# Regrouping the PE value matmuls of the NSA loop so that a group's four key tiles run together

A Trainium2 kernel in raw Bass, reviewed for correctness before it was run.

## The reference

~~~python
import jax
import jax.numpy as jnp
from jax import lax
import numpy as np
D_MODEL = 1024
BATCH = 1
SEQ = 512
DEPTH = 1
HEAD_DIM = 64
NSA_HEADS = 6
NSA_KV_HEADS = 2
NSA_GROUP = NSA_HEADS // NSA_KV_HEADS
CMP_BLOCK = 32
CMP_STRIDE = 16
CMP_HIDDEN = 256
SLC_BLOCK = 64
SLC_TOPN = 8
WIN = 512
NSA_QB = 64
FORCE_SCORE = 1e9
DIL_PAIRS = ((128, 1), (512, 4), (2048, 16))
DIL_HPG = 2
DIL_HEADS = DIL_HPG * len(DIL_PAIRS)
DIL_QB = 128
HG_HEADS = 4
HG_DIM = 64
HG_CHUNK = 64
LB_TINY = 1e-30
D_FF = 4 * D_MODEL
PLE_DIM = 256
EPS = 1e-6
NEG = -1e30
NSA_Q_W = NSA_HEADS * HEAD_DIM
NSA_KV_W = NSA_KV_HEADS * HEAD_DIM
DIL_W = DIL_HEADS * HEAD_DIM
HG_W = HG_HEADS * HG_DIM
IN_WIDTHS = (NSA_Q_W,) + (NSA_KV_W,) * 6 + (3 * NSA_HEADS,) + (DIL_W,) * 3 + (HG_W,) * 4
IN_TOTAL = sum(IN_WIDTHS)
MIX_W = NSA_Q_W + DIL_W + HG_W
kernel_name = 'hybrid_nsa_dilated_hgrn2_parallel'
def _rmsnorm(x, g):
    xf = x.astype(jnp.float32)
    y = xf * lax.rsqrt(jnp.mean(xf * xf, axis=-1, keepdims=True) + EPS)
    return (y * g.astype(jnp.float32)).astype(x.dtype)
def _softmax_masked(s, mask):
    s = jnp.where(mask, s, NEG)
    m = jnp.max(s, axis=-1, keepdims=True)
    e = jnp.where(mask, jnp.exp(s - m), 0.0)
    den = jnp.maximum(jnp.sum(e, axis=-1, keepdims=True), 1e-30)
    return e / den, (m + jnp.log(den))[..., 0]
def _alibi_slopes():
    n = NSA_HEADS + DIL_HEADS
    s = 2.0 ** (-8.0 * np.arange(1, n + 1) / n)
    quads = s.reshape(-1, 4)
    nsa = quads[:, 2:].reshape(-1)
    dil = quads[:, :2].reshape(-1)
    return jnp.asarray(nsa, jnp.float32), jnp.asarray(dil, jnp.float32)
def _compress(x, pos, w1, w2):
    B, Hk, S, Dh = x.shape
    n_cmp = (S - CMP_BLOCK) // CMP_STRIDE + 1
    idx = np.arange(n_cmp)[:, None] * CMP_STRIDE + np.arange(CMP_BLOCK)[None, :]
    blocks = jnp.take(x, jnp.asarray(idx.reshape(-1)), axis=2).reshape(B, Hk, n_cmp, CMP_BLOCK, Dh) + pos
    flat = blocks.reshape(B, Hk, n_cmp, CMP_BLOCK * Dh)
    return jax.nn.silu(flat @ w1) @ w2
def _nsa(q, kc, vc, ks, vs, kw, vw, gate_logits, cmp_pos, cmp_w1, cmp_w2, slopes):
    f32 = jnp.float32
    B, S, _ = q.shape
    dt = q.dtype
    qh = q.reshape(B, S, NSA_KV_HEADS, NSA_GROUP, HEAD_DIM).transpose(0, 2, 3, 1, 4) * (HEAD_DIM ** -0.5)
    def kvh(t):
        return t.reshape(B, S, NSA_KV_HEADS, HEAD_DIM).transpose(0, 2, 1, 3)
    gates = jax.nn.sigmoid(gate_logits.astype(f32)).reshape(B, S, NSA_KV_HEADS, NSA_GROUP, 3).transpose(0, 2, 3, 1, 4)
    k_cmp = _compress(kvh(kc), cmp_pos[0], cmp_w1[0], cmp_w2[0])
    v_cmp = _compress(kvh(vc), cmp_pos[1], cmp_w1[1], cmp_w2[1])
    n_cmp = k_cmp.shape[2]
    n_slc = S // SLC_BLOCK
    k_top = min(SLC_TOPN, n_slc)
    cmp_start = np.arange(n_cmp) * CMP_STRIDE
    cmp_end = jnp.asarray(cmp_start + CMP_BLOCK - 1)
    cmp_ctr = jnp.asarray(cmp_start + 0.5 * (CMP_BLOCK - 1), f32)
    slc_start = np.arange(n_slc) * SLC_BLOCK
    overlap = jnp.asarray(((cmp_start[:, None] < slc_start[None, :] + SLC_BLOCK)
                           & (cmp_start[:, None] + CMP_BLOCK > slc_start[None, :])).astype(np.float32))
    ks_blk = kvh(ks).reshape(B, NSA_KV_HEADS, n_slc, SLC_BLOCK, HEAD_DIM)
    vs_blk = kvh(vs).reshape(B, NSA_KV_HEADS, n_slc, SLC_BLOCK, HEAD_DIM)
    kw_pad = jnp.pad(kvh(kw), ((0, 0), (0, 0), (WIN, 0), (0, 0)))
    vw_pad = jnp.pad(kvh(vw), ((0, 0), (0, 0), (WIN, 0), (0, 0)))
    sl = slopes.reshape(1, NSA_KV_HEADS, NSA_GROUP, 1, 1)
    b_idx = jnp.arange(B)[:, None, None, None]
    h_idx = jnp.arange(NSA_KV_HEADS)[None, :, None, None]
    blk_ids = jnp.arange(n_slc)
    def block(i):
        q0 = i * NSA_QB
        t = q0 + jnp.arange(NSA_QB)
        tf = t.astype(f32)
        qi = lax.dynamic_slice_in_dim(qh, q0, NSA_QB, axis=3)
        gi = lax.dynamic_slice_in_dim(gates, q0, NSA_QB, axis=3)
        s_c = jnp.einsum('bkgqd,bknd->bkgqn', qi, k_cmp).astype(f32) - sl * jnp.abs(tf[:, None] - cmp_ctr[None, :])
        p_c, _ = _softmax_masked(s_c, cmp_end[None, :] <= t[:, None])
        o_c = jnp.einsum('bkgqn,bknd->bkgqd', p_c.astype(dt), v_cmp)
        imp = jnp.einsum('bkgqn,nm->bkqm', p_c, overlap)
        cur = (t // SLC_BLOCK)[:, None]
        forced = (blk_ids[None, :] == 0) | (blk_ids[None, :] == cur) | (blk_ids[None, :] == cur - 1)
        valid = blk_ids[None, :] <= cur
        score = jnp.where(valid, jnp.where(forced, FORCE_SCORE, imp), -FORCE_SCORE)
        top_s, top_i = lax.top_k(score, k_top)
        k_sel = ks_blk[b_idx, h_idx, top_i]
        v_sel = vs_blk[b_idx, h_idx, top_i]
        pos = top_i[..., None] * SLC_BLOCK + jnp.arange(SLC_BLOCK)
        m_s = (top_s >= 0)[..., None] & (pos <= t[:, None, None])
        dist = tf[:, None, None] - pos.astype(f32)
        s_s = jnp.einsum('bkgqd,bkqjld->bkgqjl', qi, k_sel).astype(f32) - sl[..., None] * dist[:, :, None]
        shp = s_s.shape
        p_s, _ = _softmax_masked(s_s.reshape(shp[0], shp[1], shp[2], shp[3], -1),
                                 m_s.reshape(shp[0], shp[1], 1, shp[3], -1))
        o_s = jnp.einsum('bkgqjl,bkqjld->bkgqd', p_s.reshape(shp).astype(dt), v_sel)
        kwi = lax.dynamic_slice_in_dim(kw_pad, q0, NSA_QB + WIN, axis=2)
        vwi = lax.dynamic_slice_in_dim(vw_pad, q0, NSA_QB + WIN, axis=2)
        kp = q0 - WIN + jnp.arange(NSA_QB + WIN)
        rel = t[:, None] - kp[None, :]
        m_w = (kp[None, :] >= 0) & (rel >= 0) & (rel < WIN)
        s_w = jnp.einsum('bkgqd,bknd->bkgqn', qi, kwi).astype(f32) - sl * rel.astype(f32)
        p_w, _ = _softmax_masked(s_w, m_w)
        o_w = jnp.einsum('bkgqn,bknd->bkgqd', p_w.astype(dt), vwi)
        o = gi[..., 0:1] * o_c + gi[..., 1:2] * o_s + gi[..., 2:3] * o_w
        return o.astype(dt)
    out = lax.map(block, jnp.arange(S // NSA_QB))
    return out.transpose(1, 0, 4, 2, 3, 5).reshape(B, S, NSA_Q_W)
def _dilated(q, k, v, slopes):
    f32 = jnp.float32
    B, S, _ = q.shape
    dt = q.dtype
    def heads(t):
        return t.reshape(B, S, DIL_HEADS, HEAD_DIM).transpose(0, 2, 1, 3)
    qh = heads(q) * (HEAD_DIM ** -0.5)
    kh = heads(k)
    vh = heads(v)
    groups = []
    for g, (w, d) in enumerate(DIL_PAIRS):
        hs = slice(g * DIL_HPG, (g + 1) * DIL_HPG)
        groups.append((qh[:, hs], kh[:, hs], vh[:, hs], slopes[hs], w, d))
    def block(i):
        q0 = i * DIL_QB
        t = q0 + jnp.arange(DIL_QB)
        outs, lses = [], []
        for qg, kg, vg, sg, w, d in groups:
            n_keys = w // d + 1
            dist = jnp.arange(n_keys) * d
            pos = t[:, None] - dist[None, :]
            idx = jnp.maximum(pos, 0).reshape(-1)
            qi = lax.dynamic_slice_in_dim(qg, q0, DIL_QB, axis=2)
            ki = jnp.take(kg, idx, axis=2).reshape(B, DIL_HPG, DIL_QB, n_keys, HEAD_DIM)
            vi = jnp.take(vg, idx, axis=2).reshape(B, DIL_HPG, DIL_QB, n_keys, HEAD_DIM)
            s = jnp.einsum('bhqd,bhqjd->bhqj', qi, ki).astype(f32) - sg[None, :, None, None] * dist.astype(f32)
            p, lse = _softmax_masked(s, pos >= 0)
            outs.append(jnp.einsum('bhqj,bhqjd->bhqd', p.astype(dt), vi))
            lses.append(lse)
        alpha = jax.nn.softmax(jnp.stack(lses), axis=0)
        return jnp.concatenate([outs[g] * alpha[g][..., None].astype(dt) for g in range(len(outs))], axis=1)
    out = lax.map(block, jnp.arange(S // DIL_QB))
    return out.transpose(1, 0, 3, 2, 4).reshape(B, S, DIL_W)
def _hgrn2(q, f_logit, inp, g, lb):
    f32 = jnp.float32
    B, S, _ = q.shape
    dt = q.dtype
    def heads(t):
        return t.astype(f32).reshape(B, S, HG_HEADS, HG_DIM).transpose(0, 2, 1, 3)
    qh, flh, vh = heads(q), heads(f_logit), heads(inp)
    lbh = lb.astype(f32).reshape(1, HG_HEADS, 1, HG_DIM)
    log_f = jnp.logaddexp(jnp.log(lbh + LB_TINY), jnp.log1p(-lbh) + jax.nn.log_sigmoid(flh))
    kh = -jnp.expm1(log_f)
    nc = S // HG_CHUNK
    def chunks(t):
        return t.reshape(B, HG_HEADS, nc, HG_CHUNK, HG_DIM).transpose(2, 0, 1, 3, 4)
    ar = jnp.arange(HG_CHUNK)
    causal = (ar[:, None] >= ar[None, :])[:, :, None]
    def step(state, xs):
        qc, kc, vc, lfc = xs
        b = jnp.cumsum(lfc, axis=2)
        diff = jnp.where(causal, b[:, :, :, None, :] - b[:, :, None, :, :], 0.0)
        decay = jnp.where(causal, jnp.exp(diff), 0.0)
        a = jnp.einsum('bhtd,bhsd,bhtsd->bhts', qc, kc, decay)
        o = jnp.einsum('bhts,bhse->bhte', a, vc) + jnp.einsum('bhtd,bhde->bhte', qc * jnp.exp(b), state)
        b_last = b[:, :, -1:, :]
        new_state = jnp.exp(b_last[:, :, 0, :])[..., None] * state + jnp.einsum('bhsd,bhse->bhde', kc * jnp.exp(b_last - b), vc)
        return new_state, o
    s0 = jnp.zeros((B, HG_HEADS, HG_DIM, HG_DIM), f32)
    _, o = lax.scan(step, s0, (chunks(qh), chunks(kh), chunks(vh), chunks(log_f)))
    o = o.transpose(1, 2, 0, 3, 4).reshape(B, HG_HEADS, S, HG_DIM)
    o = o * lax.rsqrt(jnp.mean(o * o, axis=-1, keepdims=True) + EPS)
    o = o.transpose(0, 2, 1, 3).reshape(B, S, HG_W) * jax.nn.silu(g.astype(f32))
    return o.astype(dt)
def setup_inputs(seed: int = 0) -> dict:
    key = jax.random.key(seed)
    ks = jax.random.split(key, 18)
    f32 = jnp.float32
    def nrm(k, shape, fan_in):
        return jax.random.normal(k, shape, f32) * (fan_in ** -0.5)
    def gain(k, shape):
        return 1.0 + 0.05 * jax.random.normal(k, shape, f32)
    return {
        'x': jax.random.normal(ks[0], (BATCH, SEQ, D_MODEL), f32),
        'p': jax.random.normal(ks[1], (DEPTH, BATCH, SEQ, PLE_DIM), f32),
        'w_in': nrm(ks[2], (DEPTH, D_MODEL, IN_TOTAL), D_MODEL),
        'w_out': nrm(ks[3], (DEPTH, MIX_W, D_MODEL), MIX_W),
        'cmp_pos': 0.02 * jax.random.normal(ks[4], (DEPTH, 2, CMP_BLOCK, HEAD_DIM), f32),
        'cmp_w1': nrm(ks[5], (DEPTH, 2, CMP_BLOCK * HEAD_DIM, CMP_HIDDEN), CMP_BLOCK * HEAD_DIM),
        'cmp_w2': nrm(ks[6], (DEPTH, 2, CMP_HIDDEN, HEAD_DIM), CMP_HIDDEN),
        'hg_lb': 0.1 * jax.random.normal(ks[7], (DEPTH, HG_W), f32),
        'g_pre_mix': gain(ks[8], (DEPTH, D_MODEL)),
        'g_post_mix': gain(ks[9], (DEPTH, D_MODEL)),
        'g_pre_mlp': gain(ks[10], (DEPTH, D_MODEL)),
        'g_post_mlp': gain(ks[11], (DEPTH, D_MODEL)),
        'w_up': nrm(ks[12], (DEPTH, D_MODEL, D_FF), D_MODEL),
        'w_down': nrm(ks[13], (DEPTH, D_FF, D_MODEL), D_FF),
        'g_ple': gain(ks[14], (DEPTH, D_MODEL)),
        'w_ple_gate': nrm(ks[15], (DEPTH, D_MODEL, D_MODEL), D_MODEL),
        'w_ple_proj': nrm(ks[16], (DEPTH, PLE_DIM, D_MODEL), PLE_DIM),
    }
def reference(x, p, w_in, w_out, cmp_pos, cmp_w1, cmp_w2, hg_lb, g_pre_mix, g_post_mix,
              g_pre_mlp, g_post_mlp, w_up, w_down, g_ple, w_ple_gate, w_ple_proj):
    nsa_slopes, dil_slopes = _alibi_slopes()
    sm = jax.nn.softmax(hg_lb.astype(jnp.float32), axis=0)
    lower_bounds = jnp.maximum(jnp.cumsum(sm, axis=0) - sm[0:1], 0.0)
    split_pts = [int(v) for v in np.cumsum(IN_WIDTHS)[:-1]]
    h = x
    for l in range(DEPTH):
        hn = _rmsnorm(h, g_pre_mix[l])
        proj = hn @ w_in[l]
        (nq, nkc, nvc, nks, nvs, nkw, nvw, ngate, dq, dk, dv, hq, hf, hi, hg) = jnp.split(proj, split_pts, axis=-1)
        o_nsa = _nsa(nq, nkc, nvc, nks, nvs, nkw, nvw, ngate, cmp_pos[l], cmp_w1[l], cmp_w2[l], nsa_slopes)
        o_dil = _dilated(dq, dk, dv, dil_slopes)
        o_hg = _hgrn2(hq, hf, hi, hg, lower_bounds[l])
        mix = jnp.concatenate([o_nsa, o_dil, o_hg], axis=-1) @ w_out[l]
        h = h + _rmsnorm(mix, g_post_mix[l])
        hn = _rmsnorm(h, g_pre_mlp[l])
        u = jnp.square(jax.nn.relu(hn @ w_up[l]))
        h = h + _rmsnorm(u @ w_down[l], g_post_mlp[l])
        gate = jax.nn.sigmoid(_rmsnorm(h, g_ple[l]) @ w_ple_gate[l])
        h = h + (p[l] @ w_ple_proj[l]) * gate
    return h
_drawn_inputs = setup_inputs
def setup_inputs(seed=0):
    import zlib
    import numpy as np
    out = dict(_drawn_inputs(seed))
    spreads = {}
    factors = {'cmp_pos': 6.727, 'g_ple': 23.925}
    for name, (base, spread) in spreads.items():
        noise = np.random.default_rng([zlib.crc32(name.encode()), seed]).standard_normal(out[name].shape)
        drawn = base * np.exp(spread * noise) if base else spread * noise
        out[name] = jnp.asarray(drawn.astype(out[name].dtype))
    for name, factor in factors.items():
        out[name] = (out[name] * factor).astype(out[name].dtype)
    return out
~~~

## The kernel before

This version passed the check below.

Parts that the change does not touch are left out, as marked.

~~~python
import concourse.bass as bass
from concourse import mybir
from contextlib import ExitStack
import numpy as np
P = 128
SEQ, DM, DFF, PLE = 512, 1024, 4096, 256
TT = SEQ // P
KT = DM // P
HD = 64
NH, NKV, NG = 6, 2, 3
CB, CS, NC, NCP = 32, 16, 31, 32
DIL = 4
MIX_ORDER = (0, 1, 2, 6, 7, 3, 4, 5)
PAN = 2048
EPS = 1e-6
NEG = -1e30
X_SPLIT = -40.0
LOG_TINY = float(np.log(1e-30))
N_IN = 18
G_PT = N_IN - 1
G_PLE = G_PT + 1
G_OUT = G_PLE + 1
G_MLP = G_OUT + 4
EIGHTHS, PAIRED = 8, 3
SKIP = 8 * PAIRED + 2
D_GATE = G_MLP + 4 * EIGHTHS
G_GATE = D_GATE - SKIP
N_PANELS = D_GATE + 4
C_NQ, C_KC, C_KS, C_VS, C_KW, C_VW, C_GT = 0, 384, 640, 768, 896, 1024, 1152
C_DQ, C_DK, C_DV, C_HQ, C_HF, C_HI, C_HG = 1170, 1554, 1938, 2322, 2578, 2834, 3090
# ... lines 31 to 33 left out
TB_NSA = TB_D12 + 2 * 2 * D12W
TB_CMP = TB_NSA + NH * SEQ
TB_RST = TB_CMP + NKV * TT * NG * NCP
TB_W = TB_RST + SEQ
SRD = 3
LEVELS = (2, 4, 8, 16, 32, 64)
HGC = 64
# ... lines 41 to 76 left out
def build(nc, xn, xt, wst, gpre, gvec, gpost, pos, w2, ctab, lmask, eye, out):
    fp32, f32r, i32 = mybir.dt.float32, mybir.dt.float32r, mybir.dt.int32
    ALU, ACT, AX = mybir.AluOpType, mybir.ActivationFunctionType, mybir.AxisListType
    ctx = ExitStack()
    with ctx:
        def sb(name, shape, dt):
            return ctx.enter_context(nc.sbuf_tensor(name, shape, dt))
        def sem(name):
            return ctx.enter_context(nc.semaphore(name))
# ... lines 86 to 92 left out
        AW = 27304
        arena = sb("arena", [P, AW], fp32)
        PB = [ctx.enter_context(nc.psum_tensor(f"bank{i}", [P, 512], fp32)) for i in range(8)]
# ... lines 96 to 105 left out
        T = view(aT, 11 * SEQ).rearrange("p (j t) -> p j t", t=SEQ)
        Q0, KS, KW, DQ0, DK0 = 0, 3, 4, 5, 8
        V = view(take(5 * SEQ), 5 * SEQ).rearrange("p (v j e) -> p v j e", v=5, e=P)
        VS, VW, DV0 = 0, 1, 2
        HG = view(take(1024), 1024).rearrange("p (j t) -> p j t", j=2)
# ... lines 111 to 116 left out
        HQ = view(aX, 1024).rearrange("p (j t) -> p j t", j=2)
        HF = view(aX + 1024, 1024).rearrange("p (j t) -> p j t", j=2)
        HI = view(aX + 2048, 1024).rearrange("p (i c) -> p i c", i=TT)
        tA, tB, tC, tD = (view(aX + 3072 + 1024 * n, 1024) for n in range(4))
        AD = view(aX + 7168, 1024).rearrange("p (h n t) -> p h n t", h=2, t=HGC)
        KKT = tC.rearrange("p (i c) -> p i c", i=TT)
        ST = tD.rearrange("p (j e c) -> p j e c", j=2, c=8)
        DX = HF
        SQ, RS = tA.rearrange("p (j t) -> p j t", j=2), tC.rearrange("p (j t) -> p j t", j=2)
        PT = view(aX, 8192).rearrange("p (a k j t) -> p a k j t", a=2, k=NKV, j=TT)
        SR = view(aX + 8192, SRD * NKV * SEQ).rearrange("p (a n) -> p a n", a=SRD * NKV)
        halves = view(aX + 8192, 2 * NC)
        CSR = view(aX + 7168, 1024).rearrange("p (k t) -> p k t", k=NKV)
        PCT = HG.rearrange("p j t -> p (j t)").rearrange("p (k t) -> p k t", k=NKV)
        VN = HG.rearrange("p j t -> p (j t)").rearrange("p (t v e) -> p t v e", t=TT, v=2)
        DPT = view(aX, 4096).rearrange("p (h i n) -> p h i n", h=2, i=TT)
        XT = view(aX, 4096).rearrange("p (k t) -> p k t", t=SEQ)
        XN = view(aT, 4096).rearrange("p (i n) -> p i n", i=TT)
# ... lines 135 to 138 left out
        KCV = view(aC, 1024).rearrange("p (b t) -> p b t", b=2)
        KD = view(aC + 1024, 1024).rearrange("p (b a u) -> p b a u", b=2, a=2)
        CT = view(aC, 1984).rearrange("p (b m k n) -> p b m k n", b=2, m=16, k=NKV)
        CTF = view(aC, 1984).rearrange("p (b m c) -> p b m c", b=2, m=16)
        CTS = [u[:, :, :].rearrange("p a t -> p (a t)")[:, 0:16 * 124].rearrange("p (m s c) -> p m s c", s=2, c=2 * NC)
               for u in (Uhi, Ulo)]
        CA = view(aC + 2048, 1024).rearrange("p (b k u) -> p b k u", b=2, k=NKV)
        GS = view(aC, 1024)
        CHN = view(aC + 1536, 512).rearrange("p (b j) -> p b j", b=2)
        CHS = view(aC + 2048, 248)
        PC = view(aC + 2048, 768)
        CHa = aC + 2816
        CH = view(CHa, 248).rearrange("p (b j n) -> p b j n", b=2, j=2)
# ... lines 152 to 154 left out
        PR = view(TB_NSA, 4096).rearrange("p (i n) -> p i n", i=TT)
        assert TB_NSA + 4096 <= TB_W
        at[0] = TB_W
        H = view(take(4096), 4096).rearrange("p (i n) -> p i n", i=TT)
        Y = view(take(4096), 4096).rearrange("p (i n) -> p i n", i=TT)
        EX = view(take(3072), 3072).rearrange("p (m j n) -> p m j n", m=3, j=2)
        aU = take(4096)
        aR = take(3 * PAN)
        U = view(aU, 4096).rearrange("p (k t) -> p k t", t=SEQ)
        TMP = view(0, 1024).rearrange("p (k t) -> p k t", k=4)
        ACC = {1: Y[:, 0:2, 0:512], 3: Y[:, 0:2, 512:1024], 2: Y[:, 2:4, 0:512], 6: Y[:, 2:4, 512:1024],
               4: EX[:, 0], 5: EX[:, 1], 7: EX[:, 2]}
        SLOT = [raw[:, 0, :], raw[:, 1, :]] + [view(aR + PAN * n, PAN) for n in range(3)]
# ... lines 168 to 170 left out
        LATE_AT = (2, 3, 4, 0)
        YG = view(aR, 4096).rearrange("p (i n) -> p i n", i=TT)
# ... lines 173 to 188 left out
        R = tab[:, TB_RST:TB_RST + SEQ]
# ... lines 190 to 354 left out
        BANK = (0, 1, 2, 3, 0, 1, 2, 3, 0, 1, 2, 3, 1, 2, 3, 0, 1, 2, 3, 1, 0, 2)
# ... lines 356 to 361 left out
        SPREAD = panel_jobs[14] + panel_jobs[16] + panel_jobs[17]
        H_JOB = [n for n, j in enumerate(jobs) if j[1] == "H"]
        H_PANELS = range(6, 14)
        NARROW = (*H_PANELS, G_PT)
# ... lines 366 to 376 left out
        def last_plain(n):
            return max(m for m in range(n) if not scaled(m))
        jobs_by = [sum(1 for j in jobs if j[0] <= g) for g in range(N_IN)]
        LEVEL_AT = {g: g - 2 for g in range(2, 9)}
        STATE = 7
        steps = [("scale0",), ("split", 1), ("norm0",)]
        for g in range(14):
            steps.append(("gemm", g))
            if g == 2:
                steps.append(("level_start",))
            if g == 2:
                steps.append(("split", g + 2))
            if g in LEVEL_AT:
                steps.append(("level_mm", LEVEL_AT[g]))
            if g == 8:
                steps.append(("state_turn",))
            if g == 9:
                steps.append(("state_mm",))
            if g == 10:
                steps.append(("hg_values",))
            if g == 0:
                steps.append(("decay_clip",))
                steps.append(("split", 2))
            if g == 3:
                steps.append(("cmp_im2col",))
            if g == 4:
                steps.append(("cmp_split",))
            if 0 < g < 13 and g != 2:
                steps.append(("split", g + 2))
            if g == 11:
                steps.append(("hg_norm",))
            if g == 0:
                steps.append(("decay",))
            if g in LEVEL_AT and LEVEL_AT[g] + 2 <= 6:
                steps.append(("level", LEVEL_AT[g] + 2))
            if g == 5:
                steps.append(("gates",))
            if g == 7:
                steps.append(("state_decay",))
        steps += [("hidden_gate",), ("nsa",)]
        PAIRS = (3, 14)
        def last_use(g):
            if g in PAIRS:
                return half_done, PAIRS.index(g) + 1
            if g < G_PT:
                return job_done, jobs_by[g]
            if g < G_OUT:
                return y_mm, 8
            if g < G_MLP:
                c = g - G_OUT
                return (half_done, 3 + c // 2) if c % 2 == 0 else (y_mm, 8 + 2 * c + 2)
            if g < G_GATE:
                c = g - G_MLP
                return ((dn_mm, 4), (dn_mm, 8), (f_mm, 8 * PAIRED + 6), (f_mm, 8 * PAIRED + 8))[c]
            c = g - G_GATE
            return (half_done, 5 + c // 2) if c % 2 == 0 else (gt_mm, 2 * c + 2)
        def level_pairs(lev):
            return tC if lev % 2 else tD
        def level_banks(lev):
            return (PB[4], PB[5]) if lev % 2 == 0 else (PB[6], PB[7])
        QUAD = ((0, 0), (1, 1), (0, 1), (1, 0))
        units = [(g, b, i) for g in range(NG) for b in range(2) for i in (3, 0, 2, 1)]
        NU, N_ROWS = len(units), NKV * len(units)
        NA = NU + TT
        TRB, OB, FB = (4, 5), 6, 7
        V_STEPS = (4,) * 8
        T_FROM = 8
        P_FROM = 20
        C_SCORES, C_TURN = 3, 11
        SPLIT_AT = {0: 15, 6: 16, 9: 17, 17: G_PLE}
        OUT_FIRST = (3, 0, 1, 2)
        HALVED = (1, 3, 4, 5, 15, 16, 17, G_PLE)
        PRODUCTS = ((3, 0), (3, 1), (0, 0), (0, 1), (1, 0), (1, 1), (2, 0), (2, 1))
        def products_at(u):
            return [u - P_FROM] if 0 <= u - P_FROM < len(PRODUCTS) else []
        def tile_of(u):
            return units[u][2] if u < NU else u - NU
        V_JOBS, T_JOBS = panel_jobs[14], panel_jobs[16] + panel_jobs[17]
        v_steps = [(n, k) for n in V_JOBS for k in range(KT)]
        fill_of = [v_steps[sum(V_STEPS[:u]):sum(V_STEPS[:u + 1])] for u in range(NU)]
        for m, n in enumerate(T_JOBS):
            for q in range(4):
                fill_of[T_FROM + 4 * m + q] = [(n, 2 * q), (n, 2 * q + 1)]
        def spread_ended(u):
            return [n for n, k in fill_of[u] if k == KT - 1] if u < NU else []
        def pieces(u):
            if NU + 2 <= u < NA:
                return [(5, 2 * (u - NU - 2)), (5, 2 * (u - NU - 2) + 1)]
            n = u - 6
            return [(n // TT, n % TT)] if 0 <= n < 5 * TT else []
        QB = PB[4:] + PB[:4]
        DOB = (0, 1, 2)
        ENDS = [(n % TT, slice(n // TT * 512, (n // TT + 1) * 512), QB[n][:, :]) for n in range(7)]
        ENDS += [(3, slice(512 + 256 * a, 768 + 256 * a), QB[(7, 0)[a]][:, 0:256]) for a in range(2)]
        ORDER = (3, 6, 2, 1, 5, 4, 7)
        SUMS = (6, 2, 1, 5, 7)
        uses = []
        for q in range(PAIRED):
            p = q - 1
            uses += [(q, "u0")] + [(p, 5)] * (q > 0) + [(q, "u1")] + [(p, 4)] * (q > 0) + [(q, "u2")]
            uses += [(p, 7)] * (q > 0) + [(q, "u3"), (q, 3), (q, 6), (q, 2), (q, 1)]
        uses += [(PAIRED, "u0"), (PAIRED - 1, 5), (PAIRED, "u1"), (PAIRED - 1, 4), (PAIRED - 1, 7)]
        USE = {key: n for n, key in enumerate(uses)}
        IN_HALVES = [(q, name) for q, name in uses if name in (6, 2, 1) or name == "u0" and q]
        M_AT = {(q, i): 7 * q + n for q in range(PAIRED) for n, i in enumerate(ORDER)}
        SLOTS = [dict(P=0, Q=2, R=3, S=1, T=4)]
        for q in range(PAIRED):
            a = SLOTS[q]
            SLOTS.append(dict(P=a["T"], Q=a["S"], R=a["Q"], S=a["R"], T=a["P"]))
        assert SLOTS[PAIRED]["S"] == G_MLP % 2 and SLOTS[PAIRED]["T"] == (G_MLP + 1) % 2
        HOME = {"u0": "S", "u1": "T", "u2": "S", "u3": "T", "b12": "R", "b22": "Q", "b11": "S", "b21": "T"}
        PANEL = {"u0": 0, "u1": 1, "u2": 4, "u3": 5, "b11": 2, "b12": 3, "b21": 6, "b22": 7}
        IN, filled = {}, [0] * 5
        for q in range(PAIRED + 1):
            for name in ("u0", "u1", "u2", "u3", "b12", "b22", "b11", "b21")[:8 if q < PAIRED else 2]:
                n = SLOTS[q][HOME[name]]
                filled[n] += 16
                IN[q, name] = slot_in[n], filled[n]
        def at_slot(q, letter):
            return SLOT[SLOTS[q][letter]]
        def use_ready(q, name):
            if name in (2, 5):
                name = {2: "b11", 5: "b22"}[name]
            if name in HOME:
                return IN[q, name], at_slot(q, HOME[name])
            n, letter = {3: (1, "P"), 6: (2, "R"), 1: (3, "P"), 4: (4, "S"), 7: (5, "T")}[name]
            return (wsum, 5 * q + n), at_slot(q, letter)
        def use_ended(n):
            if n < 0:
                return ((half_done, 4), (y_mm, 16))[n + 2]
            q, name = uses[n]
            if name in PANEL:
                return f_mm, 8 * q + 2 * int(name[1]) + 2
            return m_mm, M_AT[q, name] + 1
        def wsl(g):
            return (g + (g >= G_MLP)) % 2
        def quarter_u(s, a):
            return U[:, 4 * a:4 * a + 4, 256 * s:256 * s + 256]
        M_LEFT = {3: quarter_u(0, 0), 6: TMP, 2: quarter_u(1, 0), 1: TMP, 5: quarter_u(0, 0), 7: quarter_u(0, 1),
                  4: quarter_u(1, 1)}
        def piece(buf, q, i, h):
            return buf[:, (2 * M_AT[q, i] + h) % 5, :].rearrange("p (k t) -> p k t", k=2)
        LAST = tuple((nh, t) for nh in range(2) for t in range(TT))
        def gate_w(buf, c):
            return buf[:, 4 * (c % 2):4 * (c % 2) + 4, :].rearrange("p k n -> p (k n)")
        def gate_x(buf, t, half):
            return buf[:, t // 2, (2 * (t % 2) + half) * 512:(2 * (t % 2) + half + 1) * 512]
        GATE_X = ((0, 0), (1, 0), (0, 1), (2, 0), (1, 1), (3, 0), (2, 1), (3, 1))
        def gate_scale(c, k):
            return gvec_s[:, 1, 4 * (c % 2) + k:4 * (c % 2) + k + 1]
        block = ctx.enter_context(nc.Block())
        @block.sync
        def _(sp):
            def load_panel(g):
                if g >= 2:
                    sp.wait_ge(lo_done, g - 1)
                sp.dma_start(raw[:, g % 2, :], wst[g + SKIP * (g >= G_MLP)]).then_inc(raw_in[g % 2], 16)
            def load_xt(m):
                for k in (2 * m, 2 * m + 1):
                    sp.dma_start(XT[:, k, :], xt[k * P:(k + 1) * P, :]).then_inc(xt_in[k], 16)
            sp.dma_start(raw[:, 0, 0:512], wst[0, :, 0:512]).then_inc(w0_in, 16)
            load_xt(0)
            sp.dma_start(raw[:, 0, 512:1024], wst[0, :, 512:1024]).then_inc(w1_in, 16)
            load_xt(1)
            sp.dma_start(raw[:, 0, 1024:2048], wst[0, :, 1024:2048]).then_inc(raw_in[0], 16)
            load_xt(2)
            load_xt(3)
            load_panel(1)
            sp.dma_start(ident, eye).then_inc(eye_in, 16)
            for t in range(TT):
                sp.dma_start(XN[:, t, :], xn[t * P:(t + 1) * P, :]).then_inc(x_in[t], 16)
            sp.dma_start(rst, ctab[:, TB_RST:TB_RST + SEQ]).then_inc(rst_in, 16)
            sp.dma_start(masks[:, :, :], lmask).then_inc(mask_in, 16)
            for g in range(2, G_OUT + 4):
                load_panel(g)
                if g == G_PT:
                    for t in range(TT):
                        sp.wait_ge(*evac_of(panel_jobs[14][t]))
                        for r in range(DIL):
                            sp.dma_start(V[32 * t:32 * t + 32, DV0 + 1:DV0 + 3, r, :],
                                         VN[r:P:DIL, t, :, :]).then_inc(v_in, 16)
# ... lines 558 to 634 left out
        def _(act):
# ... lines 636 to 672 left out
            for step in steps:
# ... lines 674 to 710 left out
                elif step[0] == "gemm":
# ... lines 712 to 714 left out
                    for n in panel_jobs[step[1]]:
# ... lines 716 to 720 left out
                        if kind == "B":
                            for c, cw, part in dst:
                                ins = nc.scalar.activation(part, src[:, c:c + cw], ACT.Copy, scale=rs_h[:, tiles:tiles + 1])
                            ins.then_inc(job_evac, 1)
                            continue
# ... lines 726 to 787 left out
                elif step[0] == "nsa":
                    def t_copy(u):
                        i, a = tile_of(u), (u // TT) % 2
                        if u % TT == 0 and u >= 2 * TT:
                            act.wait_ge(pv_done, u // TT - 1)
                        if u >= NU:
                            lo_i = P if i == 0 else 0
                            for k in range(NKV):
# ... lines 796 to 803 left out
                    def value_copy(u):
                        for n in spread_ended(u):
# ... lines 806 to 808 left out
                            act.wait_ge(hgo_ev, 2)
                            for part in range(2):
                                ins = nc.scalar.activation(jobs[n][5][part], PB[FB][:, 256 * part:256 * part + 256]
                                                           .rearrange("p (v e) -> p v e", v=2), ACT.Copy,
                                                           scale=rs_h[:, jobs[n][4]:jobs[n][4] + 1])
                            ins.then_inc(job_evac, 1)
                    def product_copy(n):
                        t, nh = PRODUCTS[n]
                        act.wait_ge(y_mm, n + 1)
                        nc.scalar.activation(PR[:, t, nh * 512:(nh + 1) * 512], PB[FB][:, :], ACT.Copy).then_inc(y_ev, 1)
                    def mix_high(grp):
                        act.wait_ge(pv_done, grp + 1)
                        nc.scalar.activation(Uhi[:, grp // 2, :], PB[OB][:, :], ACT.Copy).then_inc(mix_hi, 1)
                    def copies_first(u):
                        return u in (C_TURN - 1, C_TURN)
                    for u in range(NA + 2):
# ... lines 825 to 833 left out
                        if u < NA:
                            span = slice(0, (units[u][2] + 1) * P) if u < NU else slice(P if u == NU else 0, 512)
                            for k in range(NKV):
                                n = NKV * u + k
# ... lines 838 to 863 left out
                        if u and u in SPLIT_AT:
                            hi(SPLIT_AT[u])
                        for grp, part in pieces(u):
                            if grp in (1, 3) and part == TT - 1:
                                mix_high(grp)
                    act.wait_ge(dpv_done, 1)
                    nc.scalar.activation(Xhi[:, 3, :].rearrange("p (i u r) -> p i r u", u=32, r=DIL),
# ... lines 871 to 1036 left out
        def _(dve):
# ... lines 1038 to 1120 left out
            def level_args(lev):
# ... lines 1122 to 1124 left out
                L = LEVELS[lev - 1]
# ... lines 1126 to 1131 left out
            def level_products(lev):
# ... lines 1133 to 1135 left out
                L = LEVELS[lev - 1]
# ... lines 1137 to 1154 left out
            for step in steps:
# ... lines 1156 to 1286 left out
                elif step[0] == "nsa":
# ... lines 1288 to 1327 left out
                    def normalise(u):
                        if u >= NU:
                            for k in range(NKV):
                                n = NKV * u + k
                                sr = SR[:, n % (SRD * NKV), P if u == NU else 0:512]
                                dve.wait_ge(p_exp, n + 1)
                                link(V2.reciprocal(rden[:, n:n + 1], den[:, n:n + 1]))
# ... lines 1335 to 1349 left out
                    def dil_rows(u):
                        i = u - NU
                        a = P if i == 0 else 0
                        for k in range(NKV):
# ... lines 1354 to 1367 left out
                    for u in range(NA + 2):
                        if NU <= u <= NA:
                            normalise(u - 1)
                        if u == NA:
                            mix_lo_part(2, 5)
                            out_low()
                        if NU <= u < NA and (u - NU) % 2 == 0:
                            dil_rows(u)
                            dil_rows(u + 1)
                        if u < NU:
                            g, b, i = units[u]
                            w = (i + 1) * P
# ... lines 1380 to 1388 left out
                        if u == C_SCORES:
                            cmp_distance()
                        if 1 <= u < NU:
                            normalise(u - 1)
                        for n in spread_ended(u):
# ... lines 1394 to 1413 left out
                        if u == 0:
                            lo_half(SPLIT_AT[0], 1)
                        for grp, part in pieces(u):
                            if grp in (1, 3) and part == TT - 1:
                                mix_lo_part(grp // 2, 2 + grp // 2 + 1)
                    dve.wait_ge(mix_hi, 6)
                    V2.tensor_tensor(Xlo[:, 3, :].rearrange("p (i u r) -> p i r u", u=32, r=DIL),
# ... lines 1421 to 1616 left out
        def _(pe):
# ... lines 1618 to 1662 left out
            for step in steps:
                if step[0] == "gemm":
# ... lines 1665 to 1686 left out
                    if g in H_PANELS:
                        b, part = (g - 6) // 4, (g - 6) % 4
                        n = H_JOB[b]
                        if part == 0:
                            pe.wait_ge(ct_lo, b + 1)
                            pe.wait_ge(*evac_of(bank_free(n)))
                        for m in range(4):
                            both = CTS[b][:, 4 * part + m].rearrange("p s c -> p (s c)")
                            for a, w in enumerate(W(g, m * 256, (m + 1) * 256)):
                                last = mm(job_bank(n)[0:4 * NC, 0:256], both, w, start=(part == 0 and m == 0 and a == 0),
                                          stop=(part == 3 and m == 3 and a == 1))
                        if part == 3:
                            last.then_inc(job_done, 1)
                    for n in mine:
# ... lines 1701 to 1795 left out
                elif step[0] == "nsa":
# ... lines 1797 to 1811 left out
                    def near_scores(u):
                        i = u - NU
                        q, a = slice(i * P, (i + 1) * P), P if i == 0 else 0
                        pe.wait_ge(s_ev, NKV * (u - 1))
# ... lines 1816 to 1821 left out
                    def far_scores(u):
                        i = u - NU
                        for g in range(1, 3):
                            for r in range(DIL):
# ... lines 1826 to 1839 left out
                    def near_values(i):
                        pe.wait_ge(t_ev, NKV * (NU + i + 1))
                        pe.wait_ge(s_ev, NKV * (NA - 1))
                        for blk in (1, 0)[:i + 1]:
# ... lines 1844 to 1857 left out
                    def spread(u):
                        if u == 0:
                            pe.wait_ge(rs_done, 1)
                        for n, k in fill_of[u]:
# ... lines 1862 to 1865 left out
                            if kind == "T" and k % 4 == 0:
                                first = k == 0 and n == panel_jobs[g][0]
                                pe.wait_ge(*((lo_first, HALVED.index(g) + 1) if first else (lo_done, g + 1)))
                            if k == 0 and n > SPREAD[0]:
                                pe.wait_ge(*evac_of(n - 1))
# ... lines 1871 to 1879 left out
                                last.then_inc(job_done, 1)
                    def cmp_mlp():
                        pe.wait_ge(small_in, 48)
                        pe.wait_ge(ch_done, 1)
                        for k in range(NKV):
                            for j in range(2):
                                mm(PB[OB][k * HD:(k + 1) * HD, 0:NC], w2s[:, 0, j, :], CH[:, 0, j, k * NC:(k + 1) * NC],
                                   start=(j == 0), stop=(j == 1))
                        for k in range(NKV):
                            for j in range(2):
                                last = mm(PB[OB][0:NC, 128 + k * HD:128 + (k + 1) * HD],
                                          CH[:, 1, j, k * NC:(k + 1) * NC], w2s[:, 1, j, :], start=(j == 0), stop=(j == 1))
                        last.then_inc(c2_mm, 1)
                    def cmp_scores():
                        pe.wait_ge(c2_ev, 4)
                        pe.wait_ge(s_ev, NKV * C_SCORES)
                        for g in range(NG):
                            for k in range(NKV):
                                r = slice(k * HD, (k + 1) * HD)
                                last = mm(PB[k][32 * g:32 * g + NCP, :], kcT[r, :], T[r, Q0 + g, :], start=True, stop=True)
                                if g == NG - 1:
                                    last.then_inc(cs_rows, 1)
                    def cmp_scores_turn():
                        for k in range(NKV):
                            pe.wait_ge(cs_copy, k + 1)
                            for i in range(TT):
                                last = nc.tensor.transpose(PB[k][:, i * 96:(i + 1) * 96], CSR[0:96, k, i * P:(i + 1) * P],
                                                           ident_s[0:96, 0:96])
                            last.then_inc(cs_mm, 1)
                    def turn_cmp():
                        pe.wait_ge(cs_p, 1)
                        pe.wait_ge(t_ev, NKV * (C_TURN - 2))
                        for k in range(NKV):
                            for i in range(TT):
                                last = nc.tensor.transpose(PB[TRB[k]][0:96, i * P:(i + 1) * P],
                                                           PC[:, k * 384 + i * 96:k * 384 + (i + 1) * 96], ident)
                            last.then_inc(ct_mm, 1)
                    def transposes(u):
                        i = tile_of(u)
                        blocks = range(i + 1) if u < NU else range(1 if i == 0 else 0, 4)
                        for k in range(NKV):
                            n = NKV * u + k
                            pe.wait_ge(p_done, n + 1)
                            if u == 0:
                                pe.wait_ge(hgo_ev, 2)
                            else:
                                pe.wait_ge(t_ev, n - 1)
                            if u == C_TURN - 2:
                                pe.wait_ge(ct_ev, k + 1)
                            for j in blocks:
                                last = nc.tensor.transpose(PB[TRB[k]][:, j * P:(j + 1) * P],
                                                           SR[:, n % (SRD * NKV), j * P:(j + 1) * P], ident)
                            last.then_inc(t_mm, 1)
                    def values(grp, s):
                        g, b = grp // 2, grp % 2
                        if s == 0:
                            pe.wait_ge(t_ev, NKV * TT * (grp + 1))
                            if b == 0:
                                pe.wait_ge(mix_lo, 2 + g)
                        for k in range(NKV):
                            last = mm(PB[OB][k * HD:(k + 1) * HD, s * P:SEQ], V[:, (VS, VW)[b], s, k * HD:(k + 1) * HD],
                                      PT[:, grp % 2, k, s, s * P:SEQ], start=(b == 0 and s == 0), stop=False)
                        if b == 1 and s == TT - 1:
                            for k in range(NKV):
                                last = mm(PB[OB][k * HD:(k + 1) * HD, :], vcR[32 * g:32 * g + NCP, k, :],
                                          PCT[32 * g:32 * g + NCP, k, :], start=False, stop=True)
                        if s == TT - 1:
                            last.then_inc(pv_done, 1)
                    for first in range(0, NA, 2):
                        pair = (first, first + 1)
                        for u in pair:
                            if u < NU:
                                scores(u)
                            else:
                                near_scores(u)
                        if first >= NU:
                            for u in pair:
                                far_scores(u)
                        if first:
                            transposes(first - 2)
                        if first == C_SCORES - 1:
                            cmp_scores()
                        for u in pair:
                            if u < NU:
                                spread(u)
                            if u == 0:
                                cmp_mlp()
                            if u == C_SCORES - 1:
                                cmp_scores_turn()
                            if u > first and products_at(u):
                                for grp, part in pieces(first) + pieces(u):
                                    values(grp, part)
                                transposes(u - 2)
                            for n in products_at(u):
                                product(n)
                        if C_TURN in pair:
                            turn_cmp()
                            for grp, part in pieces(first) + pieces(first + 1):
                                values(grp, part)
                        if first and not products_at(first + 1):
                            transposes(first - 1)
                        if C_TURN not in pair and not products_at(first + 1):
                            for grp, part in pieces(first) + pieces(first + 1):
                                values(grp, part)
                    transposes(NA - 2)
                    near_values(0)
                    near_values(1)
                    transposes(NA - 1)
                    near_values(2)
                    near_values(3)
                    far_values()
                    pe.wait_ge(y_ev, 8)
                    w_out_part(0, (3, 2, 0, 1))
            w_out_part(1, range(TT))
            w_out_part(2, range(TT))
            w_out_part(3, range(TT))
            def turn_h():
                for t in range(TT):
                    pe.wait_ge(*((h_front, 1) if t == TT - 1 else (h_done, t + 1)))
                    for k, u in [(k, t) for k in range(4 + t)] + [(4 + t, u) for u in range(t + 1)]:
                        if t == TT - 1 and k == 4:
                            pe.wait_ge(h_done, TT)
                        last = nc.tensor.transpose(QB[k][:, u * P:(u + 1) * P], H[:, u, k * P:(k + 1) * P], ident)
                        if t == TT - 1 and u == TT - 1:
                            last.then_inc(h_turned, 1)
            def turn_gate(t):
                pe.wait_ge(h_done, TT + t + 1)
                for half in range(2):
                    for k in range(4):
                        last = nc.tensor.transpose(QB[4 * half + t][:, k * P:(k + 1) * P],
                                                   H[:, t, (4 * half + k) * P:(4 * half + k + 1) * P], ident)
                    last.then_inc(h_turned, 1)
            turn_h()
            def use_w(n, a, b):
                return Whi[:, (n + 1) % 2, a:b], Wlo[:, (n + 1) % 2, a:b]
            def up_products(q, c):
                n = USE[q, f"u{c}"]
                split = (q, f"u{c}") in IN_HALVES
                if split:
                    pe.wait_ge(use_lo_half, IN_HALVES.index((q, f"u{c}")) + 1)
                else:
                    pe.wait_ge(use_lo, n + 1)
                for f in range(2 * c, 2 * c + 2):
                    v = 8 * q + f
                    if v >= 4:
                        pe.wait_ge(f_relu, v - 3)
                    for k in range(KT):
                        if v == 0:
                            pe.wait_ge(x_lo, k + 1)
                        if split and k == KT // 2 and f == 2 * c:
                            pe.wait_ge(use_lo, n + 1)
                        o = k * 256 + (f % 2) * P
                        done = three(QB[v % 4][:, :], use_w(n, o, o + P), X(k, slice(0, SEQ)), k == 0, k == KT - 1)
                    done.then_inc(f_mm, 1)
            def seventh(q, i):
                n, m = USE[q, i], M_AT[q, i]
                split = (q, i) in IN_HALVES
                if split:
                    pe.wait_ge(use_lo_half, IN_HALVES.index((q, i)) + 1)
                else:
                    pe.wait_ge(use_lo, n + 1)
                if m >= 2:
                    pe.wait_ge(m_acc, 2 * (m - 1))
                else:
                    pe.wait_ge(x_lo, KT)
                for k in range(4):
                    if k % 2 == 0:
                        pe.wait_ge(op_lo, 2 * m + k // 2 + 1)
                    if split and k == 2:
                        pe.wait_ge(use_lo, n + 1)
                    for j in range(2):
                        o = (k % 2) * 256 + j * P
                        left = tuple(b[:, (2 * m + k // 2) % 5, o:o + P] for b in (Uhi, Ulo))
                        done = three(QB[4 + 2 * (m % 2) + j][:, :], left, use_w(n, k * 512, (k + 1) * 512),
                                     k == 0, k == 3)
                done.then_inc(m_mm, 1)
            for q in range(PAIRED):
                up_products(q, 0)
                if q:
                    seventh(q - 1, 5)
                up_products(q, 1)
                if q:
                    seventh(q - 1, 4)
                up_products(q, 2)
                if q:
                    seventh(q - 1, 7)
                up_products(q, 3)
                for i in (3, 6, 2, 1):
                    seventh(q, i)
            up_products(PAIRED, 0)
            seventh(PAIRED - 1, 5)
            up_products(PAIRED, 1)
            seventh(PAIRED - 1, 4)
# ... lines 2073 to 2199 left out
def kernel(**inputs):
# ... lines 2201 to 2223 left out
    for name in arrays:
        arrays[name] = _np.ascontiguousarray(arrays[name])
        args.append(nc.dram_tensor(name, arrays[name].shape, _mybir.dt.from_np(arrays[name].dtype),
                                   kind="ExternalInput").ap())
    args.append(nc.dram_tensor("out", (SEQ, DM), _mybir.dt.float32, kind="ExternalOutput").ap())
# ... lines 2229 to 2232 left out
~~~

## The change

The value products of each (group, branch) but the last were spread over four units of the NSA loop, one key tile per unit. The new helper `at_once` issues all four tiles of a group at the unit where its first tile used to run. This is possible because `values` already waits at `s == 0` for all the group's transposed probabilities. The last group keeps its split over the two final units, and the ACT and DVE streams keep their `pieces` schedule.

~~~diff
--- before.py
+++ after.py
@@ -463,8 +463,12 @@
             if NU + 2 <= u < NA:
                 return [(5, 2 * (u - NU - 2)), (5, 2 * (u - NU - 2) + 1)]
             n = u - 6
             return [(n // TT, n % TT)] if 0 <= n < 5 * TT else []
+        def at_once(u):
+            if u >= NU + 2:
+                return pieces(u)
+            return [(grp, part) for grp, s in pieces(u) if s == 0 for part in range(TT)]
         QB = PB[4:] + PB[:4]
         DOB = (0, 1, 2)
         ENDS = [(n % TT, slice(n // TT * 512, (n // TT + 1) * 512), QB[n][:, :]) for n in range(7)]
         ENDS += [(3, slice(512 + 256 * a, 768 + 256 * a), QB[(7, 0)[a]][:, 0:256]) for a in range(2)]
@@ -1966,21 +1970,21 @@
                                 cmp_mlp()
                             if u == C_SCORES - 1:
                                 cmp_scores_turn()
                             if u > first and products_at(u):
-                                for grp, part in pieces(first) + pieces(u):
+                                for grp, part in at_once(first) + at_once(u):
                                     values(grp, part)
                                 transposes(u - 2)
                             for n in products_at(u):
                                 product(n)
                         if C_TURN in pair:
                             turn_cmp()
-                            for grp, part in pieces(first) + pieces(first + 1):
+                            for grp, part in at_once(first) + at_once(first + 1):
                                 values(grp, part)
                         if first and not products_at(first + 1):
                             transposes(first - 1)
                         if C_TURN not in pair and not products_at(first + 1):
-                            for grp, part in pieces(first) + pieces(first + 1):
+                            for grp, part in at_once(first) + at_once(first + 1):
                                 values(grp, part)
                     transposes(NA - 2)
                     near_values(0)
                     near_values(1)
~~~

## The check

The check is the build for the chip, then a run in the instruction-level simulator with its race detector on. The run must end, and the outputs must be finite and agree with the reference within bounds. The ways it can end:

A. it passes
B. a data race: two accesses to the same memory (SBUF, PSUM or DRAM) that nothing orders, a PSUM bank conflict among them
C. a semaphore race: a wait that different increments can meet, or an increment or clear that is not ordered with a wait and can change what the wait sees
D. deadlock or hang: instructions wait on each other for ever, whether the build finds the cycle, the simulator stops, or the run times out
E. NaN or inf turns up in an output or on the way
F. wrong values: finite, but they differ from the reference by more than the check allows
G. a read of memory that was never written or still holds another tile's data, or an access out of bounds
H. the build refuses the kernel: no space, an operand or instruction that the hardware rules do not allow, or a check of the builder such as low-precision accumulation
I. the chip stops the program with an error

## The review, before the run

**Schedule in numbers.** NU = 24, NA = 28, TT = 4, NKV = 2. `pieces(u)` gives one part per unit for u = 6..25 and two parts at u = 26 and 27. `at_once` gives whole groups 0 to 4 at u = 6, 10, 14, 18 and 22, and leaves 26 and 27 alone. Every (grp, part) is still issued exactly once and in order, so `pv_done` still totals six.

**Safe: probabilities.** `values(grp, 0)` waits `t_ev >= NKV * TT * (grp + 1)`, which covers all four tiles of `PT[grp % 2]`. Reuse of `PT` by `t_copy` waits `pv_done`, which now only arrives earlier.

**Safe: bank OB.** A group with b == 0 waits `mix_lo >= 2 + g` before its start matmul. DVE raises it at u = 13 and 21, ahead of PE's groups 2 and 4 at 14 and 22. `mix_high` waits `pv_done`. These waits sit where they did before, so no cycle appears. At u = 23, group 4 waits `t_ev >= 40`, which is units up to 19, already transposed.

**Safe: `vcR`.** `cmp_scores` waits `c2_ev >= 4` long before its first use.

**Doubtful: V tiles in group 0.** In pair (6, 7), part 3 of group 0 now runs right after `spread(7)`, which ends the fourth job of panel 14. Formerly parts 2 and 3 ran in pair (8, 9), after `spread(8)` had waited `evac_of(n - 1)` for that job. If VS comes from panel 14, PE reads `V[:, VS, 3]` while ACT may still be writing it. The waits in between are `p_done >= 12`, `t_ev >= 10`, `t_ev >= 8` and `mix_lo >= 2`, and they would not cover that copy. The omitted job table decides whether VS is in that panel.

**Least trusted: PCT in group 1.** In pair (10, 11), `C_TURN` = 11 selects this branch:
- `turn_cmp()` transposes PC into `PB[TRB[k]]` and increments `ct_mm`.
- `values` now runs for (1,0), (1,1), (1,2) and (1,3).
- Only then does `transposes(first - 1)`, which is `transposes(9)`, run.

Part (1,3) satisfies `b == 1 and s == TT - 1`, so it also issues the compressed-branch matmul reading `PCT[32 * g:32 * g + NCP, k, :]`. PCT is the evacuated result of `turn_cmp`, and `ct_ev` signals that evacuation. The only PE wait on it shown is in `transposes`: `if u == C_TURN - 2: pe.wait_ge(ct_ev, k + 1)`, that is, unit 9.

Before the change, pair (10, 11) issued only (1,0) and (1,1). Part (1,3) came in pair (12, 13), after `transposes(9)` had waited for `ct_ev`. That incidental order is gone.

No other wait replaces it. `turn_cmp` waits `cs_p >= 1` and `t_ev >= 18`; `values(1, 0)` waits `t_ev >= 16`. All of these can be met before the copy into PCT. The copy itself can start only after `ct_mm`, which PE raised just before. The copying engine's write and PE's read of the same SBUF bytes are therefore unordered. PE's program order does not help, since the engines synchronise only through semaphores (the Trainium skill, "Trainium Architecture — The Big Picture").

PCT overlays HG (and VN), which has been written, so the early read would most likely return stale finite data rather than NaN. The numbers would be wrong too, but the race detector should report the access first. Groups 3 and 5 read PCT well after the `ct_ev` wait and are safe.

**Shapes, dtypes, PSUM flags.** These are unchanged. The start flag remains on s == 0 of b == 0, and stop remains on the compressed matmul.

Chances: A 2%, B 91%, C 1%, D 1%, E 1%, F 2%, G 2%, H 0%, I 0%.

Forecast: B

## The result

The version failed with a data race.

~~~text
RaceCondition: Single-core race (core 0)
READ(arena) without proper synchronization with prior op WRITE(arena) which is Activation instruction #138, but this READ is only synchronized with Activation instructions through #135.
Prior Instruction I-548 : ACT Activation wait:S[ct_mm]>=1 out=[dt.float32@arena_set+13952:[[27304, 96], [1, 512]]] in=[dt.float32@bank4_set:[[512, 96], [1, 512]], 0, 1, 0] func=ActivationFunctionType.Copy  update:S[ct_ev]++1
Current Instruction I-4052 :  PE Matmult out=[dt.float32@bank6_set:[[512, 64], [1, 512]]] in=[dt.float32@arena_set+13952:[[27304, 32], [1, 512]], dt.float32@arena_set+15352:[[27304, 32], [1, 64]]] start_tensor_calc=False stop_tensor_calc=True tile_size=(32, 64) tile_position=(0, 0) 
~~~

## The repair

A later version passed the same check. Against the failing version:

~~~diff
--- before.py
+++ after.py
@@ -461,19 +461,19 @@
             return [n for n, k in fill_of[u] if k == KT - 1] if u < NU else []
         def pieces(u):
             if NU + 2 <= u < NA:
                 return [(5, 2 * (u - NU - 2)), (5, 2 * (u - NU - 2) + 1)]
             n = u - 6
             return [(n // TT, n % TT)] if 0 <= n < 5 * TT else []
         def at_once(u):
             if u >= NU + 2:
                 return pieces(u)
-            return [(grp, part) for grp, s in pieces(u) if s == 0 for part in range(TT)]
+            return [(grp, part) for grp, s in pieces(u) if s == 2 * (grp == 1) for part in range(TT)]
         QB = PB[4:] + PB[:4]
         DOB = (0, 1, 2)
         ENDS = [(n % TT, slice(n // TT * 512, (n // TT + 1) * 512), QB[n][:, :]) for n in range(7)]
         ENDS += [(3, slice(512 + 256 * a, 768 + 256 * a), QB[(7, 0)[a]][:, 0:256]) for a in range(2)]
         ORDER = (3, 6, 2, 1, 5, 4, 7)
         SUMS = (6, 2, 1, 5, 7)
         uses = []
         for q in range(PAIRED):
             p = q - 1
~~~

## Why

**The fault.** The failing version brings the last matmul of group 1 forward, past the wait that ordered it behind the write of its operand.

`turn_cmp` transposes PC into `PB[TRB[k]]` and raises `ct_mm`. The message shows ACT then copying the k = 0 bank to PCT and raising `ct_ev`; the code of the copies is left out, and the one for k = 1 is taken to be alike. The reader is the tail of `values`:

`if b == 1 and s == TT - 1:` … `PCT[32 * g:32 * g + NCP, k, :], start=False, stop=True)`

`values` has no wait for PCT. Its waits are on `t_ev` and, when `b == 0`, on `mix_lo`. The only PE wait on `ct_ev` shown is in `transposes`: `if u == C_TURN - 2: pe.wait_ge(ct_ev, k + 1)`, which is unit 9. There it stands before new transposes into `PB[TRB[k]]`, so it guards the banks that `turn_cmp` filled. As far as the printed code shows, PCT's read was ordered because it came after that wait in PE's program.

**Order in the pair (10, 11).** `C_TURN` is 11, so PE issues:
- `scores(10)`, `scores(11)`, `transposes(8)` and the spreads;
- `turn_cmp()`;
- the values of the pair;
- `transposes(9)`, which holds the `ct_ev` wait.

Before the change the values of this pair were `pieces(10) + pieces(11)`, that is (1,0) and (1,1). Part (1,3) has n = 7, so u = 13, and it ran in the pair (12, 13), after `transposes(9)`.

After the change `at_once(10)` yields (1,0) to (1,3) and `at_once(11)` yields nothing. Part (1,3), with its PCT matmul, therefore runs between `turn_cmp` and `transposes(9)`. The waits around it are `cs_p >= 1`, `t_ev >= 18` and `t_ev >= 16`. None of them implies the copy.

**The message.** It fits this piece by piece:
- The write is an ACT Copy that waits `S[ct_mm]>=1`, reads `bank4_set` (`TRB[0]`), covers 96 partitions by 512 and updates `S[ct_ev]++1`. That is the PCT copy for k = 0.
- The read is a PE Matmult into `bank6_set` (OB = 6) from the same offset, 13952. It covers 32 partitions by 512, with start False and stop True, at `tile_position=(0, 0)`. That is the `vcR` and PCT matmul with g = 0 and k = 0, hence group 1.
- PE is ordered behind ACT through #135, and the copy is #138.

**The repair.** One line changes: the filter becomes `s == 2 * (grp == 1)`. Groups 0, 2, 3 and 4 still start at their s = 0 unit. Group 1 now starts at s = 2, u = 12, in the pair (12, 13). There the order is `transposes(10)`, `transposes(11)`, then the values. `transposes(9)`, with `ct_ev >= 1` and `ct_ev >= 2`, already stands in the pair before. PE therefore passes a real semaphore wait on the copy before it reads PCT. This cures the race; it does not silence the check. The protection is still indirect, though, and another move of these calls could lose it again.

A wait of PE on `ct_ev >= 2` placed directly before the PCT matmul would state the dependence where it belongs (not run).

**Not settled.** The message names only one pair of accesses. By the same reading the k = 1 copy is unordered too. The message does not say which wait gave PE its knowledge up to #135. What values the early read would have seen is not shown either.

## On a chip

The fault is real on a chip: ACT and PE run independently and meet only at semaphores (the Trainium skill, "Trainium Architecture — The Big Picture"), so PE could stream PCT before or during ACT's copy and add a wrong compressed-branch product, with nothing in the kernel to report it. Whether the copy would happen to win, given that PE issues several transposes and matmuls in between, is a matter of timing that nothing shown measures.

## The review in hindsight

The review was right in both letter and place. The deciding step was to list the calls of the pair (10, 11) in PE order and see that part (1,3) brings the PCT matmul ahead of `transposes(9)`, the only holder of a PE wait on `ct_ev` in the printed code. It then checked that `t_ev >= 18`, `t_ev >= 16` and `cs_p >= 1` do not stand in for it. The tool message names exactly that copy and that matmul.

Its other doubt, that group 0 might read `V[:, VS, 3]` too early, was left open because the job table is not printed. The passing repair still runs group 0 in the pair (6, 7), with the same order of calls, so that doubt did not correspond to a race the check sees. The remark that the early read would most likely return stale finite data was a guess, and the run stopped before any value could bear on it.

## What to carry to other kernels

When calls are regrouped or moved earlier on one engine, list every operand of every instruction that moves, including matmuls that only the last trip issues. For each operand, name the wait that covers its writer and find where that wait stands in the new order. A wait placed for one purpose, here the reuse of a PSUM bank, may be the only thing ordering a different read further down, and moving that read above the wait removes the order without touching any semaphore.
